# A change to a kernel

A Trainium2 kernel in raw Bass. Each change is traced through the code before it is run; then its result is given, and at the end why.

## The inputs

From the reference program:

~~~python
D_MODEL = 1024
BATCH = 1
SEQ = 256
DEPTH = 4
CHUNK = 64
N_MIXERS = 3
N_RET = (DEPTH + 2) // 3
N_CONV = (DEPTH + 1) // 3
N_SB = DEPTH // 3
RET_HEADS = 4
RET_DK = D_MODEL // RET_HEADS
RET_DV = 2 * D_MODEL // RET_HEADS
ROPE_BASE = 10000.0
CONV_WIDTH = 31
SB_HEADS = 16
SB_DH = D_MODEL // SB_HEADS
SB_BLOCK = 128
D_FF = 4 * D_MODEL
EPS = 1e-6
DEPTH_2 = 2
CONV_WIDTH_2 = D_MODEL
CONV_K = 3
POOL_WIDTH = D_MODEL
POOL_GROUPS = 4
POOL_WINDOWS = (2, 4, 8, 16)
N_HEADS = 16
N_KV_HEADS = 4
HEAD_DIM = D_MODEL // N_HEADS
WINDOW = 128
BLOCK = 128
N_BUCKETS = 32
MAX_DISTANCE = 128
N_BRANCHES = 3
D_FF_2 = -(-8 * D_MODEL // (3 * 256)) * 256
NEG_INF = -1e30
Q_WIDTH = N_HEADS * HEAD_DIM
KV_WIDTH = N_KV_HEADS * HEAD_DIM
IN_SIZES = (CONV_WIDTH_2, CONV_WIDTH_2, CONV_WIDTH_2, POOL_WIDTH, Q_WIDTH, KV_WIDTH, KV_WIDTH,
            D_MODEL, D_MODEL, D_MODEL)
IN_TOTAL = sum(IN_SIZES)
_drawn_inputs = setup_inputs
def setup_inputs(seed=0):
    out = dict(first_inputs(seed))
    for name, value in second_inputs(seed + 1).items():
        if name != "x":
            out[name + "_2"] = value
    return out
def setup_inputs(seed=0):
    import zlib
    import numpy as np
    out = dict(_drawn_inputs(seed))
    spreads = {}
    factors = {'ret_gn_b': 4.958,
     'conv_pw1_b': 7.506,
     'conv_dw_b': 3.756,
     'conv_ln_w': 3.452,
     'conv_ln_b': 7.954,
     'conv_pw2_b': 4.692,
     'sb_q_norm': 8.0,
     'sb_k_norm': 8.0,
     'pool_scale_2': 5.308,
     'attn_sink_2': 8.0,
     'g_ffn_2': 3.052,
     'g_final_2': 8.071,
     'rel_bias_2': 3.796}
    for name, (base, spread) in spreads.items():
        noise = np.random.default_rng([zlib.crc32(name.encode()), seed]).standard_normal(out[name].shape)
        drawn = base * np.exp(spread * noise) if base else spread * noise
        out[name] = __import__('jax').numpy.asarray(drawn.astype(out[name].dtype))
    for name, factor in factors.items():
        out[name] = (out[name] * factor).astype(out[name].dtype)
    return out
~~~

## The kernel

This version passes the check below. Parts that the changes do not touch are left out, as marked.

~~~python
import numpy as np
import concourse.bass as bass
from concourse import mybir
F32 = mybir.dt.float32
F32R = mybir.dt.float32r
ALU = mybir.AluOpType
WITH_SQRT, WITH_EXP_AND_LN, WITH_SILU = 3, 6, 18
ACT = mybir.ActivationFunctionType
AX = mybir.AxisListType
P = 128
D = 1024
SEQ = 256
# ... lines 13 to 16 left out
RET_HEADS, RET_DK, RET_DV, CHUNK = 4, 256, 512, 64
# ... lines 18 to 25 left out
FFN1_CHUNKS = 8
FFN2_CHUNKS = D_FF2 // 256
# ... lines 28 to 31 left out
    at, n = {}, 0
    for name, size in sizes:
        at[name] = n
        n += size
    return at, n
def constant_tables():
# ... lines 38 to 46 left out
    half = RET_DK // 2
    inv = (f(10000.0) ** (-np.arange(half, dtype=f) / f(half))).astype(f)
    ang = (np.arange(SEQ, dtype=f)[:, None] * inv[None, :]).astype(f)
    out["rope"] = np.concatenate(
        [a.reshape(2, P, half).transpose(1, 0, 2).reshape(P, -1) for a in (np.cos(ang), np.sin(ang))],
        axis=1).astype(f)
    before = s < t
# ... lines 54 to 57 left out
    for w in POOL_WINDOWS:
# ... lines 59 to 61 left out
        mats.append(m.reshape(2, P, SEQ).transpose(1, 0, 2).reshape(P, -1))
# ... lines 63 to 77 left out
def lay_out_weights(a):
    out = []
    def unit(*pieces):
        out.extend(piece.reshape(-1) for piece in pieces)
# ... lines 82 to 84 left out
    def cols(w, first, second=None):
        second = first + 256 if second is None else second
        unit(rows_on_partitions(w[:, first:first + 256]), rows_on_partitions(w[:, second:second + 256]))
    def tokens(w, first, second=None):
        second = first + 256 if second is None else second
        w = np.concatenate([w[:, first:first + 256], w[:, second:second + 256]], axis=1)
        unit(rows_on_partitions(w[:D // 2]), rows_on_partitions(w[D // 2:]))
    def rows(w):
# ... lines 93 to 99 left out
    def row_units(w):
        for i in range(0, w.shape[0], 512):
            rows(w[i:i + 512])
    def mlp1(i):
        for kind, t in ffn_order(FFN1_CHUNKS):
            if kind == "A":
                (tokens if t == 0 else cols)(a["ffn_w1"][i], 512 * t)
            else:
                rows(a["ffn_w2"][i][512 * t:512 * t + 512])
    def retention(j):
        w, wo = a["ret_w_in"][j], a["ret_w_out"][j]
        token_units(w[:, :2 * D])
        for h in range(RET_HEADS + 1):
# ... lines 113 to 115 left out
            if h > 0:
                rows(wo[RET_DV * (h - 1):RET_DV * h])
    def hybrid(j):
# ... lines 119 to 141 left out
        for kind, t in ffn_order(FFN2_CHUNKS):
            if kind == "A":
                (tokens if t == 0 else cols)(a["w_gu_2"][j], 256 * t, D_FF2 + 256 * t)
            else:
                rows(a["w_down_2"][j][256 * t:256 * t + 256])
# ... lines 147 to 154 left out
    for half in range(2):
        for part in range(3):
            tokens(w, D * part + 512 * half)
# ... lines 158 to 176 left out
def unit_widths():
    mlp1 = [UNIT] * (2 * FFN1_CHUNKS)
    mlp2 = [UNIT if kind == "A" else UNIT // 2 for kind, _ in ffn_order(FFN2_CHUNKS)]
# ... lines 180 to 182 left out
class Place:
# ... lines 184 to 192 left out
        self.row = 0
        self.it = None
        self.per = {}
# ... lines 196 to 207 left out
    def at(self, value, name, times=1, over=1):
        if self.it is None:
            return value
        return value + self.it * (self.per[name] * times // over)
    def due(self, name, n=1):
        assert self.it is None
# ... lines 214 to 216 left out
    before = S.counts()
    with engine.Fori(0, count) as it:
        S.it, S.per = it, per
        body()
    S.it = None
# ... lines 222 to 224 left out
def mlp_walk(engine, S, chunks, per, first, step, last):
    first()
    step(True)
    loops, rest = divmod(chunks - 2, 2)
    def body():
        step(False)
        step(False)
    repeat(engine, S, loops, per, body)
    if rest:
        step(False)
    last()
def build_program(nc, stream, columns, stacked_taps, u_rows, x_in, rows, tables, rel_bias, bias_rows, scratch, out):
# ... lines 237 to 241 left out
    with ctx:
        def sb(name, shape, dt=F32):
            return ctx.enter_context(nc.sbuf_tensor(name, shape, dt))
        def sem(name):
            return ctx.enter_context(nc.semaphore(name))
# ... lines 247 to 269 left out
        acc = ctx.enter_context(nc.psum_tensor("acc", [P, 2, D], F32))
# ... lines 271 to 274 left out
        piece_used = sem("piece_used")
# ... lines 276 to 305 left out
        added = sem("added")
        conv_gated = sem("conv_gated")
        mean_ready = sem("mean_ready")
        delta_ready = sem("delta_ready")
        centred = sem("centred")
        squared = sem("squared")
        normed = sem("normed")
        softplus_ready = sem("softplus_ready")
        weights_ready = sem("weights_ready")
        max_ready = sem("max_ready")
        exp_ready = sem("exp_ready")
        z_full = sem("z_full")
        z_drained = sem("z_drained")
        turned_full = sem("turned_full")
        turned_drained = sem("turned_drained")
        out_full = sem("out_full")
        out_drained = sem("out_drained")
        opened = sem("opened")
        x_full = sem("x_full")
        x_drained = sem("x_drained")
        y_full = sem("y_full")
        y_drained = sem("y_drained")
        bias_product = sem("bias_product")
        bias_vec = sem("bias_vec")
        vec = sem("vec")
        sca = sem("sca")
        x_in_place = [sem(f"x_in_place{a}") for a in range(2)]
        loaded = sem("loaded")
        cols_in = sem("cols_in")
        first_gain_in = sem("first_gain_in")
        quarter_in = [sem(f"quarter_in{i}") for i in range(2)]
        quarter_hi = sem("quarter_hi")
        quarter_lo = sem("quarter_lo")
        root_primed = sem("root_primed")
        table = sem("table")
        gn_rows = sem("gn_rows")
        bias_in = [sem(f"bias_in{i}") for i in range(2)]
        row_in = sem("row_in")
        three_hi = sem("three_hi")
        three_lo = sem("three_lo")
        zeroed = sem("zeroed")
# ... lines 347 to 352 stand in the diff
        def place_of(u, piece):
            return slice(piece * UNIT // 2, piece * UNIT // 2 + widths[u] // 2)
        def quarter(n):
            return slice(n * UNIT // 4, (n + 1) * UNIT // 4)
        def parts(u, piece, n):
            return [w[u % 2][:, place_of(u, piece)].rearrange("p (k n) -> p k n", n=n) for w in (w_hi, w_lo)]
        def colv(name, i, n=1):
            return cols[:, col_at[name] + i:col_at[name] + i + n]
        def four(s):
            return slice(4 * s, 4 * s + 4)
        def tiles(ap, t=SEQ):
            return ap.rearrange("p (k t) -> p k t", t=t)
        R_Q, R_K = tiles(work[:, 0:2048]), tiles(work[:, 2048:4096])
        R_DECAY = work[:, 4096:5632].rearrange("p (h t) -> p h t", h=RET_HEADS)
        R_COS, R_SIN = (work[:, a:a + 256].rearrange("p (a d) -> p a d", a=2) for a in (5632, 5888))
        R_GAIN = work[:, 6144:6656].rearrange("p (g d) -> p g d", g=2)
        R_V = work[:, 10240:12288].rearrange("p (b a d) -> p b a d", b=2, a=2)
        R_SG = work[:, 8192:10240].rearrange("p (b a d) -> p b a d", b=2, a=2)
        R_S = work[:, 7680:8064]
        R_GN = work[:, 12288:13312].rearrange("p (g d) -> p g d", g=2)
        R_N = work[:, 13312:14336].rearrange("p (a d) -> p a d", a=2)
        R_T = work[:, 14336:15360].rearrange("p (a d) -> p a d", a=2)
        R_ROT = work[:, 6656:7680].rearrange("p (a d) -> p a d", a=2)
        UW = SEQ + SHIFTS * STEPS - 1
        XW = SEQ + SHIFTS * (STEPS - 1)
        C_U = tiles(work[:, 0:KT * UW], UW)
        C_Y, C_SQ = tiles(work[:, 2304:4352]), tiles(work[:, 4352:6400])
        C_NEG, C_DELTA, C_DSQ = (val[:, 1, a:a + SEQ] for a in (256, 512, 768))
        C_GATE = tiles(gate[:].rearrange("p b n -> p (b n)"))
        C_MEAN = work[:, 6400:6528]
        C_M = work[:, 6528:6784]
        C_B = work[:, 6784:7808]
        C_T = tiles(work[:, 8192:8704])
        C_TAPS = work[:, 7808:8000].rearrange("p (n s) -> p n s", n=len(STACKED_TILES))
        C_EYE = work[:, 8064:8096]
        C_STAT = work[:, 10240:16384].rearrange("p (n b s c) -> p n b s c", n=len(STACKED_TILES), b=SHIFTS, s=STEPS)
        C_X = [region[:, SHIFTS * XW * i:SHIFTS * XW * (i + 1)].rearrange("p (b t) -> p b t", b=SHIFTS)
               for region, i in ((hid_both[:].rearrange("p h k t -> p (h k t)").bitcast(F32), 0),
                                 (hid_both[:].rearrange("p h k t -> p (h k t)").bitcast(F32), 1),
                                 (hid_both[:].rearrange("p h k t -> p (h k t)").bitcast(F32), 2),
                                 (val[:].rearrange("p b n -> p (b n)"), 0))]
# ... lines 394 to 420 left out
        def wide(n):
            return slice(512 * n, 512 * n + 512)
        B_HOT, B_REL, B_VEC = work[:, 15360:15872], work[:, 8064:8192], work[:, 15872:16384]
        TABLES_BIAS, TABLES_RET, TABLES_CONV, TABLES_SB, TABLES_SINK, TABLES_POOL = 6, (6, 15), 7, 11, (16, 18), (17, 19)
        CONV_FIRST = 16 + 2 * FFN1_CHUNKS
# ... lines 426 to 428 left out
        def _(sp):
            S = Place()
            def load():
# ... lines 432 to 434 left out
                for piece in range(2):
                    rows_n = P * n // D
                    row = S.at(S.row, "row")
                    src = stream[row:row + rows_n, :] if S.it is None else stream[bass.ds(row, rows_n), :]
# ... lines 439 to 450 left out
            def mlp(chunks, width):
                def step(first):
                    load()
                    load()
                mlp_walk(sp, S, chunks, {"u": 4, "row": 2 * P * (UNIT + width) // D}, load, step, load)
# ... lines 456 to 458 left out
            for piece in range(2):
                src = stream[2 * P * piece:2 * P * (piece + 1), :].rearrange("(p a) n -> p a n", a=2)
                sp.dma_start(raw[0][:, quarter(2 * piece)], src[:, 0, :]).then_inc(quarter_in[piece], 16)
                sp.dma_start(raw[0][:, quarter(2 * piece + 1)], src[:, 1, :]).then_inc(arrived[0][piece], 16)
# ... lines 463 to 468 left out
            for mixer_units in (14, 6, 8, 16):
                loads(mixer_units)
                mlp(FFN1_CHUNKS, UNIT)
            for layer in range(2):
# ... lines 473 to 475 left out
                mlp(FFN2_CHUNKS, UNIT // 2)
# ... lines 477 to 483 left out
        def _(pool):
# ... lines 485 to 494 left out
            def gain_row(chunks):
                S.c += chunks
                pool.wait_ge(act_lo_done, S.c - 1)
                fetch(val[:, S.c % 2, :], row_of(rows["gains"][S.due("gains") - 1, :]), gain_in)
# ... lines 499 to 502 left out
            def retention(j):
# ... lines 504 to 508 left out
                fetch(R_GAIN[:, 0, :], row_of(rows["ret_q_norm"][j, :]))
                fetch(R_GAIN[:, 1, :], row_of(rows["ret_k_norm"][j, :]))
                fetch(work[:, 4096:5632], tables["decay"])
                if j:
                    gain_row(FFN1_CHUNKS)
# ... lines 514 to 516 left out
                for h in range(RET_HEADS):
                    if h:
                        region_free()
                    fetch(R_GN[:, 0, :], row_of(rows["ret_gn_w"][j, RET_DV * h:RET_DV * (h + 1)]), gn_rows)
                    fetch(R_GN[:, 1, :], row_of(rows["ret_gn_b"][j, RET_DV * h:RET_DV * (h + 1)]), gn_rows)
# ... lines 522 to 551 left out
            fetch(C_B, row_of(rows["conv_pw2_b"][0, :]))
# ... lines 553 to 556 left out
            for part in range(4):
                hs = slice(4 * part, 4 * part + 4)
# ... lines 559 to 562 left out
            gain_row(FFN1_CHUNKS)
            stack_tiles()
            gain_row(4)
            region_free()
            fetch(S_MASK, tables["sb_mask"])
            fetch(S_TRI, tables["from_here"])
            fetch(S_GAIN[:, 0, :], row_of(rows["sb_q_norm"][0, :]))
            fetch(S_GAIN[:, 1, :], row_of(rows["sb_k_norm"][0, :]))
            zero(S_ONES, 1.0)
            gain_row(FFN1_CHUNKS)
            gain_row(2)
            retention(1)
            gain_row(4)
            region_free()
            fetch(ROW, row_of(rows["final_norm"]), row_in)
            pool.wait_ge(stored, 80)
            flat = scratch.rearrange("h t r -> h (t r)")
            for layer in range(2):
                if layer:
                    region_free()
                fetch(work[:, 15880:15912], row_of(rows["sink"][layer, :]))
                zero(H_U[:, :, 0:1])
                zero(H_U[:, :, SEQ + 1:SEQ + 2])
                def bias_tile(j):
                    for i in range(2):
                        h = 8 * (j // 4) + 4 * i + j % 4
                        fetch(H_BIAS[:, j % 2, i, :],
                              flat[h, 0:P * 511].rearrange("(t r) -> t r", r=511)[:, 127:511], bias_in[j % 2])
                bias_tile(0)
                bias_tile(1)
                gain_row(FFN2_CHUNKS if layer else FFN1_CHUNKS)
                for j in range(2, 8):
                    region_free()
                    bias_tile(j)
                region_free()
                fetch(work[:, 12296:14344], tables["pool"])
                gain_row(8)
            region_free()
            fetch(ROW, row_of(rows["g_final"]), row_in)
        @block.tensor
        def _(pe):
            S = Place()
            mm, tr = nc.tensor.matmul, nc.tensor.transpose
            row_norm_next = [False]
            halves = []
            def open_piece(piece, n):
                pe.wait_ge(lo_done, S.at(2 * S.u + 1 + piece, "u", 2))
                return parts(S.u, piece, n)
            def close(last, pieces=1):
                last.then_inc(piece_used, pieces)
            def open_pair():
                if S.p >= 2:
                    pe.wait_ge(drained[S.p % 2], S.at(S.p // 2, "p", 1, 2))
                S.p += 1
                return pair[(S.p - 1) % 2]
            def open_ring():
                if S.q >= 2:
                    pe.wait_ge(ring_drained[S.q % 2], S.q // 2)
                S.q += 1
                return acc[:, (S.q - 1) % 2, :]
            def await_drained(p):
                pe.wait_ge(drained[p % 2], p // 2 + 1)
            def await_chunks(n):
                S.c += n
                pe.wait_ge(act_lo_done, S.at(S.c, "c"))
            def three(o, a_hi, a_lo, b_hi, b_lo, start, stop):
                mm(o, a_hi, b_hi, start=start, stop=False)
                mm(o, a_hi, b_lo, start=False, stop=False)
                return mm(o, a_lo, b_hi, start=False, stop=stop)
            def unit_f(a_hi=act_hi, a_lo=act_lo, middle=None, quarters=None):
                o = open_pair()
                for piece in range(2):
                    h, l = open_piece(piece, 2 * P)
                    for n in range(2):
                        if n == 1 and quarters is not None:
                            quarters(piece)
                        b = (2 * piece + n) * SEQ
                        for k in range(KT):
                            last = three(o[:, b:b + SEQ], h[:, k, n * P:(n + 1) * P], l[:, k, n * P:(n + 1) * P],
                                         a_hi[:, k, :], a_lo[:, k, :], k == 0, k == KT - 1)
                    close(last)
                    if piece == 0 and middle is not None:
                        middle()
                S.u += 1
            def unit_both(both=act, quarter=None, middle=None, quarters=None):
                for piece in range(2):
                    o = open_pair()
                    h, l = open_piece(piece, 2 * P)
                    by_bank = quarters is None and (piece == 1 or quarter is None)
                    for k in range(KT if by_bank else 0):
                        for n in range(2):
                            mm(tiles(o[:, 512 * n:512 * n + 512]), h[:, k, n * P:(n + 1) * P], both[:, :, k, :],
                               start=k == 0, stop=False)
                        for n in range(2):
                            last = mm(o[:, 512 * n:512 * n + SEQ], l[:, k, n * P:(n + 1) * P], both[:, 0, k, :],
                                      start=False, stop=k == KT - 1)
                    for n in range(0 if by_bank else 2):
                        if (piece, n) == (0, 1) and quarter is not None:
                            quarter()
                        if n == 1 and quarters is not None:
                            quarters(piece)
                        b, cs = 512 * n, slice(n * P, (n + 1) * P)
                        for k in range(KT):
                            mm(tiles(o[:, b:b + 512]), h[:, k, cs], both[:, :, k, :], start=k == 0, stop=False)
                            last = mm(o[:, b:b + SEQ], l[:, k, cs], both[:, 0, k, :], start=False, stop=k == KT - 1)
                    close(last)
                    if piece == 0 and middle is not None:
                        middle()
                S.u += 1
            def unit_t(middle=None, quarters=None, by_half=False):
                o = open_pair()
                for piece in range(2):
                    h, l = open_piece(piece, 512)
                    for a in range(2):
                        if a == 1 and quarters is not None:
# ... lines 678 to 682 left out
                        if by_half and (piece, a) == (1, 0):
                            last.then_inc(token_half, 1)
                    close(last)
                    if piece == 0 and middle is not None:
                        middle()
                S.u += 1
            def keep_busy(m, n):
                for _ in range(n):
                    mm(IDLE, m, m, start=True, stop=True)
# ... lines 692 to 697 left out
            def first_half():
                halves[:] = [open_pair()]
                turn_half(0, 0)
                turn_half(0, 1)
            def first_unit(mode, turn_at=5, by_half=False):
                halves.append(open_pair())
                if mode == "F":
                    o = [acc[:, a, 0:512] for a in range(2)]
                else:
                    both = open_pair()
                    o = [both[:, 512 * a:512 * (a + 1)] for a in range(2)]
                pieces = []
                for a in range(2):
                    for k in range(KT):
                        if k % 4 == 0:
                            await_chunks(1)
                            if a == 0 and S.u == 0:
                                pe.wait_ge(quarter_lo, k // 4 + 1)
                                pieces.append(parts(0, k // 4, 512))
                            elif a == 0:
                                pieces.append(open_piece(k // 4, 512))
                        if a == 0 and S.u == 0 and k % 4 == 2:
                            pe.wait_ge(lo_done, k // 4 + 1)
                        h, l = pieces[k // 4]
                        last = three(o[a], act_hi[:, k, P * a:P * a + P],
                                     act_lo[:, k, P * a:P * a + P], h[:, k % 4, :], l[:, k % 4, :],
                                     k == 0, k == KT - 1)
                        if by_half and (a, k) == (0, KT - 1):
                            last.then_inc(token_half, 1)
                        if a == 0 and k in (turn_at, turn_at + 1):
                            turn_half(1, k - turn_at)
                close(last, 2)
                S.u += 1
                if mode == "F":
                    halves[:] = [open_pair()]
            def turn_first():
                pe.wait_ge(first_copied, S.due("first_copied"))
                transpose_into(halves[0], xs[:, 0, :].rearrange("p (a d) -> p a d", a=2))
            def unit_r(a_hi, a_lo, at, k_n, first, final, quarter=None, by_half=False, last_tile=None):
                def add(a, n, i, h, l):
# ... lines 738 to 744 stand in the diff
                            if (n, a) == (1, 1) and quarter is not None:
                                quarter()
                            if by_half and n == 0:
                                await_chunks(1)
                            for i in range(k_n):
                                last = add(a, n, i, h, l)
                        close(last)
                else:
                    pieces = []
                    for a in range(2):
                        if by_half:
                            await_chunks(1)
                        for n in range(2):
                            if a == 0:
                                pieces.append(open_piece(n, 512))
                            for i in range(k_n):
                                if (a, n, i) == (0, 0, 3) and last_tile is not None:
                                    last_tile()
                                last = add(a, n, i, *pieces[n])
                                if (a, n, i) == (1, 1, 0) and k_n == 4 and not row_norm_next[0]:
                                    first_half()
                            if (a, n) != (1, 1):
                                last.then_inc(acc_quarter, 1)
                    close(last, 2)
                S.u += 1
                if final and k_n != 4 and not row_norm_next[0]:
                    first_half()
            def transposes(src):
                transpose_into(open_pair(), src)
                return S.p - 1
            def transpose_into(o, src):
                for f in range(4):
                    for a in range(2):
                        last = tr(o[:, f * SEQ + P * a:f * SEQ + P * a + P], src[:, a, f * P:(f + 1) * P], ident[:])
                last.then_inc(pair_full, 1)
            def mul_b(k_n, first, final):
                await_chunks(1)
                unit_r(hid_hi, hid_lo, 4 * ((S.c - 1) % 2), k_n, first, final)
            def mlp1():
# ... lines 784 to 796 stand in the diff
                    pe.wait_ge(gated_ready, S.due("gated_ready"))
                    transposes(R_N)
                uses = []
                for i in range(4):
                    if i == 0:
                        first_unit("T", 3 if with_bias else 5, by_half=True)
                    else:
                        if i == 3 and with_bias:
                            pe.wait_ge(table, 16 * TABLES_BIAS)
                            pe.wait_ge(zeroed, 2)
                            mm(acc[:, 0, 0:512], B_REL, B_HOT, start=True, stop=True).then_inc(bias_product, 1)
                        unit_t(by_half=True)
                        pe.wait_ge(qk_ready, S.due("qk_ready"))
                        uses.append(transposes(R_ROT))
                def last_turn(piece):
                    if piece == 1:
                        pe.wait_ge(qk_ready, S.due("qk_ready"))
                        uses.append(transposes(R_ROT))
                for h in range(RET_HEADS + 1):
                    if h < RET_HEADS:
                        v_use = S.p
                        unit_t(quarters=last_turn if h == 0 else None, by_half=True)
                    if h == 0:
                        for use in uses:
                            await_drained(use)
                    elif h < RET_HEADS:
                        turn_gated()
                    if h < RET_HEADS:
                        o = open_pair()
                        for s in range(2):
                            to, frm = (slice(0, SEQ), slice(0, SEQ)) if s == 0 else (slice(SEQ, SEQ + P), slice(P, SEQ))
                            for f in (2 * h, 2 * h + 1):
                                last = mm(o[:, to], R_K[:, f, s * P:(s + 1) * P], R_Q[:, f, frm],
                                          start=f == 2 * h, stop=f == 2 * h + 1)
                        last.then_inc(pair_full, 1)
                        s_use = S.p - 1
                        unit_t()
                        await_drained(v_use)
                        await_drained(s_use)
                        o = open_pair()
                        mm(o[:, 0:512], R_S[:, 0:P], R_V[:, h % 2, 0, :], start=True, stop=True)
                        mm(o[:, 512:1024], R_S[:, P:2 * P], R_V[:, h % 2, 0, :], start=True, stop=False)
                        mm(o[:, 512:1024], R_S[:, 2 * P:3 * P], R_V[:, h % 2, 1, :], start=False, stop=True
                           ).then_inc(pair_full, 1)
                    if h > 0:
                        await_chunks(1)
                        unit_r(hid_hi, hid_lo, 4 * ((S.c - 1) % 2), 4, h == 1, h == RET_HEADS,
                               quarter=turn_gated if h == RET_HEADS - 1 else None)
            def conformer():
                def convolve(n):
# ... lines 847 to 849 left out
                    for g in range(STEPS):
                        for b in range(SHIFTS):
                            rows_b = slice(P // SHIFTS * b, P // SHIFTS * (b + 1))
                            last = mm(o[rows_b, 0:SEQ], C_STAT[:, n, b, g, :], C_X[n % 4][:, b, SHIFTS * g:SHIFTS * g + SEQ],
# ... lines 854 to 857 left out
                first_unit("F")
# ... lines 859 to 865 left out
                for k in (2, 3):
                    last = mm(o[:, 0:SEQ], C_MEAN, C_Y[:, k, :], start=k == 2, stop=k == 3)
# ... lines 868 to 871 left out
                mm(o[:, 0:SEQ], C_MEAN, C_T[:, 0, :], start=True, stop=False)
                mm(o[:, 512:512 + SEQ], C_MEAN, C_SQ[:, 0, :], start=True, stop=False)
                await_drained(uses[5])
                mm(o[:, 0:SEQ], C_MEAN, C_Y[:, 7, :], start=False, stop=True).then_inc(mean_ready, 1)
                pe.wait_ge(squared, 4)
                mm(o[:, 512:512 + SEQ], C_MEAN, C_SQ[:, 7, :], start=False, stop=True).then_inc(pair_full, 1)
                keep_busy(ident[:], 24)
                for i in range(2):
                    unit_r(act_hi, act_lo, 4 * i, 4, i == 0, i == 1, by_half=True)
            def stick_breaking():
                def open_for(name):
                    if name in S_X:
                        if S_X[name]:
                            pe.wait_ge(x_drained, S_X[name])
                        return acc[:, 0, :], x_full
                    if name in S_Y:
                        if S_Y[name]:
                            pe.wait_ge(y_drained, S_Y[name])
                        return acc[:, 1, :], y_full
                    return open_pair(), pair_full
                def turn(name, i):
# ... lines 893 to 899 left out
                def z(j):
# ... lines 901 to 903 left out
                    for i in range(2):
                        hs = slice(64 * i, 64 * i + 64)
                        mm(o[:, 512 * i:512 * i + SEQ], S_K[hs, j, 0:P], S_Q[hs, j, :], start=True, stop=True)
                    for i in range(2):
                        hs = slice(64 * i, 64 * i + 64)
                        last = mm(o[:, 512 * i + SEQ:512 * i + SEQ + P], S_K[hs, j, P:SEQ], S_Q[hs, j, P:SEQ],
                                  start=True, stop=True)
                    last.then_inc(full, 1)
                def suffix_sums(j):
                    pe.wait_ge(scores_ready, S.due("scores_ready"))
                    o, full = open_for(f"s{j}")
                    for i in range(2):
                        m, b = S_L[:, j % 4, i, :], 512 * i
                        mm(o[:, b:b + SEQ], S_TRI, m[:, 0:SEQ], start=True, stop=False)
                        mm(o[:, b + P:b + SEQ], S_ONES, m[:, SEQ:SEQ + P], start=False, stop=True)
                        last = mm(o[:, b + SEQ:b + SEQ + P], S_TRI, m[:, SEQ:SEQ + P], start=True, stop=True)
                    last.then_inc(full, 1)
                def outputs(j):
# ... lines 922 to 925 left out
                    for s in range(2):
                        for i in range(2):
                            w, vs = S_Z[:, j % 4, i, :], P * j + 64 * i
                            rows_i, cs = slice(64 * i, 64 * i + 64), slice(P * s, SEQ)
                            last = mm(o[rows_i, cs], S_V[:, s, vs:vs + 64], w[:, SEQ * s:SEQ + P * s],
                                      start=s == 0, stop=s == 1)
                    last.then_inc(full, 1)
                def projected(n, a, at=(0, 1, 2, 3)):
                    h, l = pieces[n]
                    for i in at:
                        last = three(acc[:, a, 512 * n:512 * (n + 1)], hid_hi[:, i, P * a:P * a + P],
                                     hid_lo[:, i, P * a:P * a + P], h[:, i, :], l[:, i, :], i == 0, False)
                    return last
                first_unit("T")
                unit_t(quarters=lambda piece: turn("q0", 0) if piece else None)
                unit_t(quarters=lambda piece: turn("k0", 1) if piece else None)
# ... lines 942 to 948 left out
                def second_k(piece):
# ... lines 950 to 952 left out
                    else:
                        turn("q1", 0)
# ... lines 955 to 957 left out
                unit_t(quarters=lambda piece: turn("k1", 1) if piece else outputs(3))
                v_uses.append(S.p - 1)
# ... lines 960 to 964 left out
                pieces = [open_piece(0, 512)]
# ... lines 966 to 968 left out
                close(projected(0, 1))
# ... lines 970 to 972 left out
                pieces.append(open_piece(1, 512))
# ... lines 974 to 980 left out
                close(projected(1, 1, (2, 3)))
# ... lines 982 to 984 left out
            def hybrid(layer):
                base = 8 * layer
                def unit_kv():
                    o = open_pair()
                    for piece in range(2):
                        h, l = open_piece(piece, 2 * P)
                        for n in range(2):
                            b, cs = 512 * piece + SEQ * n, slice(P * n, P * (n + 1))
                            for k in range(KT):
                                if piece == 0:
                                    ops = (h[:, k, cs], l[:, k, cs], act_hi[:, k, :], act_lo[:, k, :])
                                else:
                                    ops = (act_hi[:, k, cs], act_lo[:, k, cs], h[:, k, :], l[:, k, :])
                                last = three(o[:, b:b + SEQ], *ops, k == 0, k == KT - 1)
                        close(last)
                    S.u += 1
                def z(j):
# ... lines 1002 to 1006 left out
                    o = acc[:, 0, :]
                    for a in range(2):
                        for i in range(2):
                            b, hs = 512 * i + SEQ * a, slice(64 * i, 64 * i + 64)
                            last = mm(o[:, b:b + SEQ], H_Q[hs, j, P * a:P * a + P], H_K[hs, j // 4, :],
                                      start=True, stop=True)
                    last.then_inc(z_full, 1)
                def turn(j, outs):
# ... lines 1015 to 1019 left out
                    o = acc[:, 1, :]
# ... lines 1021 to 1026 left out
                def outputs(j, turns):
                    pe.wait_ge(turned_drained, base + turns)
                    pe.wait_ge(out_drained, base + j)
                    o = acc[:, 1, :]
                    for s in range(2):
                        for i in range(2):
                            hs, vs = slice(64 * i, 64 * i + 64), P * (j // 4) + 64 * i
                            last = mm(o[hs, 0:SEQ], H_V[:, s, vs:vs + 64], H_PT[:, j % 2, i, s, :],
# ... lines 1035 to 1041 left out
                def at_quarter(slot):
                    if slot - 1 in HEADS_AT:
                        j = HEADS_AT[slot - 1]
                        turn(j, sum(1 for s in HEADS_AT if s + 3 <= slot))
                first_unit("F")
                unit_both(quarter=turn_first)
# ... lines 1048 to 1062 left out
                for i in range(2):
                    o = open_pair()
                    for k in range(4 * i, 4 * i + 4):
                        b = (k % 4) * SEQ
                        for s, t0, t1, start, stop in ((0, 0, P - reach, True, True), (1, P - reach, SEQ, True, False),
                                                       (0, P - reach, P + reach, False, True)):
                            last = mm(o[:, b + t0:b + t1], H_UP[:, s, k * P:(k + 1) * P],
# ... lines 1070 to 1074 left out
                for i in range(2):
                    o = acc[:, i, :]
                    h, l = open_piece(i, 2 * P)
                    for n in range(4):
                        cs = slice((n % 2) * P, (n % 2 + 1) * P)
                        for k in (n // 2 * 2, n // 2 * 2 + 1):
                            last = three(o[:, n * SEQ:(n + 1) * SEQ], h[:, k, cs], l[:, k, cs],
                                         hid_hi[:, 4 * i + k, :], hid_lo[:, 4 * i + k, :], k % 2 == 0, k % 2 == 1)
                    close(last)
# ... lines 1084 to 1112 left out
        def _(act):
            S = Place()
            run = nc.scalar.activation
            def split_piece(v, piece):
                slot, part = v % 2, place_of(v, piece)
                act.wait_ge(arrived[slot][piece], S.at(16 * (v // 2 + 1), "u", 16, 2))
                if v >= 2:
                    act.wait_ge(piece_used, S.at(2 * (v - 2) + piece + 1, "u", 2))
# ... lines 1121 to 1126 left out
            def next_unit():
                ahead(S.u + 1)
                S.u += 1
                act.wait_ge(piece_used, S.at(2 * S.u, "u", 2))
# ... lines 1131 to 1137 left out
            def copy_first():
                run(xs[:, 0, :].rearrange("p (a d) -> p a d", a=2), acc[:, :, 0:512], ACT.Copy).then_inc(first_copied, 1)
# ... lines 1140 to 1157 left out
            def round_chunk(dst, src=None):
                if src is None:
# ... lines 1160 to 1163 left out
            def hid(k_n=4):
                at = 4 * (S.c % 2)
                return hid_hi[:, at:at + k_n, :]
# ... lines 1167 to 1190 left out
            def norm_first():
                def high(n):
                    act.wait_ge(arrived[0][n // 2] if n % 2 else quarter_in[n // 2], 16)
                    run(w_hi[0][:, quarter(n)], raw[0][:, quarter(n)], ACT.Copy).then_inc(
# ... lines 1195 to 1243 left out
            def piece_done(piece):
                act.wait_ge(piece_used, S.at(2 * S.u + piece + 1, "u", 2))
            def mlp1():
# ... lines 1247 to 1266 left out
                mlp_walk(act, S, FFN1_CHUNKS, {"u": 4, "split": 4, "p": 4, "c": 2, "v": 2}, first_a, make, last_b)
            def last_b():
                S.u += 1
            def mlp2():
# ... lines 1271 to 1295 left out
                mlp_walk(act, S, FFN2_CHUNKS, {"u": 4, "split": 4, "p": 4, "c": 2, "v": 4}, first_a, make, last_b)
            def retention():
# ... lines 1298 to 1304 left out
                def unit_end():
                    S.u += 1
                    act.wait_ge(piece_used, 2 * S.u)
                for i in range(4):
                    ahead(S.u + 1)
                    o, done, slot = use()
                    for a in range(2):
# ... lines 1312 to 1318 left out
                        for g in (2 * a, 2 * a + 1):
                            cs = slice(SEQ * g, SEQ * (g + 1))
                            last = run(gate[:, slot, cs], xs[:, i % 2, cs], ACT.Square, scale=RET_DK ** -0.5,
# ... lines 1322 to 1355 left out
            def conformer():
# ... lines 1357 to 1407 left out
                for i in range(2):
                    for a in range(2):
                        act.wait_ge(normed, S.due("normed"))
                        t = slice(P * a, P * (a + 1))
# ... lines 1412 to 1418 left out
            def stick_breaking():
                def unit_end():
                    S.u += 1
                    act.wait_ge(piece_used, 2 * S.u)
# ... lines 1423 to 1428 left out
                def take_v(half):
                    o, done, slot = unit_end()
                    run(S_V[:, :, 512 * half:512 * (half + 1)], o[:].rearrange("p (a d) -> p a d", a=2),
# ... lines 1432 to 1436 left out
                def turned(name):
                    act.wait_ge(x_full, S_X[name] + 1)
                    o, done = acc[:, 0, :], x_drained
# ... lines 1440 to 1518 left out
            def hybrid(layer):
# ... lines 1520 to 1527 left out
                def turned(j):
# ... lines 1529 to 1531 left out
                    run(H_PT[:, j % 2, :, :, :], acc[:, 1, :].rearrange("p (h a t) -> p h a t", h=2, a=2),
# ... lines 1533 to 1536 left out
                def low_unit(dst, between=None):
                    due = S.split == S.u + 1
                    for piece in range(2):
# ... lines 1540 to 1543 left out
                        if piece == 0 and between is not None:
# ... lines 1545 to 1561 left out
                for slot in range(14):
                    if slot % 2 == 0 and slot:
                        f = slot // 2 - 1
                        S.u += 1
                        act.wait_ge(piece_used, 2 * S.u)
# ... lines 1567 to 1650 left out
        def _(dve):
# ... lines 1652 to 1664 left out
            def next_unit():
                ahead(S.u + 1)
                S.u += 1
                dve.wait_ge(piece_used, S.at(2 * S.u, "u", 2))
# ... lines 1669 to 1690 left out
            def rest_chunk(hi, lo, src=None):
                if src is None:
# ... lines 1693 to 1697 left out
            def rest_hid(at, k_n=4):
                rest_chunk(hid_hi[:, at:at + k_n, :], hid_lo[:, at:at + k_n, :])
# ... lines 1700 to 1714 left out
            def residual(a, n):
                if (a, n) == (1, 1):
                    dve.wait_ge(piece_used, 2 * S.u)
                else:
                    dve.wait_ge(acc_quarter, S.due("acc_quarter"))
                tt(x[:, a, wide(n)], acc[:, a, wide(n)], x[:, a, wide(n)], ALU.add).then_inc(x_ready, 1)
# ... lines 1721 to 1732 left out
            def norm_first():
                def low(a, g):
                    ts_ = slice(P * a, P * (a + 1))
                    rest_chunk(act_hi[:, four(g), ts_], act_lo[:, four(g), ts_], tiles(val[:, g, wide(a)], P))
                def rest(n):
                    dve.wait_ge(hi_done if n % 2 else quarter_hi, n // 2 + 1)
                    tt(w_lo[0][:, quarter(n)], raw[0][:, quarter(n)], w_hi[0][:, quarter(n)].bitcast(F32),
# ... lines 1740 to 1769 left out
            def norm(row=False, short=False):
# ... lines 1771 to 1775 left out
                def lows(a):
                    o, done, _ = use()
                    for g in range(2):
                        ts_ = slice(P * a, P * (a + 1))
# ... lines 1780 to 1821 left out
            def mlp1():
# ... lines 1823 to 1829 left out
                def make(first):
                    at = S.c % 2
                    for piece in range(2):
                        if not first:
                            split_piece(S.u + 1, piece)
                        part = slice(512 * piece, 512 * (piece + 1))
# ... lines 1836 to 1847 left out
                mlp_walk(dve, S, FFN1_CHUNKS, {"u": 4, "split": 4, "p": 4, "c": 2, "v": 2, "g": 4}, first_a, make, last_b)
            def mlp2():
# ... lines 1850 to 1879 left out
                mlp_walk(dve, S, FFN2_CHUNKS, {"u": 4, "split": 4, "p": 4, "c": 2, "v": 4, "g": 6}, first_a, make, last_b)
            def retention(layer):
                def halves(ap, h):
                    return ap.rearrange("p a (g h d) -> p a g h d", g=2, h=2)[:, :, :, h, :]
                def rotate(i, turned_use):
# ... lines 1885 to 1887 left out
                    for g in range(4):
                        a, cs = g // 2, slice(SEQ * (g % 2), SEQ * (g % 2 + 1))
                        last = stt(R_N[:, a, cs], xs[:, i % 2, SEQ * g:SEQ * (g + 1)], rstd[:, g:g + 1], gain,
# ... lines 1891 to 1913 left out
                if layer == 0:
                    dve.wait_ge(bias_product, 1)
                    copy(B_VEC, acc[:, 0, 0:512]).then_inc(bias_vec, 1)
                for h in range(RET_HEADS + 1):
# ... lines 1918 to 1922 left out
                    else:
                        o, done = fetch_pair()
                        half = four(S.c % 2)
                        if h < RET_HEADS:
                            copy(val[:, S.c % 2, :], o[:]).then_inc(done, 1)
                            rest_chunk(hid_hi[:, half, :], hid_lo[:, half, :])
                        else:
                            rest_chunk(hid_hi[:, half, :], hid_lo[:, half, :], tiles(o[:]))
# ... lines 1931 to 1966 left out
                    if h > 0:
                        if h < RET_HEADS - 1:
                            ahead(S.u + 1)
                        elif h < RET_HEADS:
                            split_piece(S.split, 0)
                        S.u += 1
            def conformer(layer):
# ... lines 1974 to 1994 left out
                def gated(i):
# ... lines 1996 to 2002 left out
                    two = slice(2 * i, 2 * i + 2)
# ... lines 2004 to 2047 left out
                def half(i, a):
                    y = C_Y[:, four(i), P * a:P * (a + 1)]
                    t = slice(P * a, P * (a + 1))
# ... lines 2051 to 2056 left out
                def rest(i, a):
                    t = slice(P * a, P * (a + 1))
# ... lines 2059 to 2061 left out
                half(0, 0)
                dve.wait_ge(rstd_ready, S.seen["rstd_ready"])
                nc.vector.memset(small[:, 121:122], 0.0).then_inc(done, 1)
                half(0, 1)
                rest(0, 0)
                half(1, 0)
                rest(0, 1)
                half(1, 1)
# ... lines 2070 to 2075 left out
            def stick_breaking(layer):
                dve.wait_ge(table, 16 * TABLES_SB)
                def banks(name):
                    if name in S_X:
                        dve.wait_ge(x_full, S_X[name] + 1)
                        return acc[:, 0, :], x_drained
                    if name in S_Y:
                        dve.wait_ge(y_full, S_Y[name] + 1)
                        return acc[:, 1, :], y_drained
# ... lines 2085 to 2186 left out
            def hybrid(layer):
# ... lines 2188 to 2206 left out
                def scores(j):
# ... lines 2208 to 2212 left out
                    o = acc[:, 0, :].rearrange("p (h a s) -> p h a s", h=2, a=2)
# ... lines 2214 to 2232 left out
                def outputs(j):
                    dve.wait_ge(out_full, base + j + 1)
                    copy(val[:, S.c % 2, SEQ * (j % 4):SEQ * (j % 4 + 1)], acc[:, 1, 0:SEQ]).then_inc(out_drained, 1)
                def join_unit(dst, behind=None, between=None):
                    due = S.split == S.u + 1
                    for piece in range(2):
                        if due:
                            split_piece(S.u + 1, piece)
                        part = slice(512 * piece, 512 * (piece + 1))
                        join(dst[:, part], dst[:, part])
                        await_drained(S.p - 1)
                        if behind is not None:
                            behind(part)
                        if piece == 0 and between is not None:
# ... lines 2247 to 2252 left out
                def scaled_pool(i, dst):
                    for n in range(4):
                        cs = slice(SEQ * n, SEQ * (n + 1))
                        last = stt(dst[:, cs], acc[:, i, cs], colv(f"pool_scale{layer}", 4 * i + n), H_SIGP[:, i, cs],
# ... lines 2257 to 2316 left out
                for i in range(2):
                    dve.wait_ge(piece_used, 2 * S.u - 1 + i)
# ... lines 2319 to 2381 left out
def kernel(**inputs):
# ... lines 2383 to 2388 left out
        array = np.ascontiguousarray(array)
        arrays[name] = array
        return nc.dram_tensor(name, array.shape, mybir.dt.from_np(array.dtype), kind="ExternalInput").ap()
    order = [h for j in range(8) for h in (8 * (j // 4) + j % 4,) * 2 + (8 * (j // 4) + 4 + j % 4,) * 2]
    rows = {k: given(k, a[k]) for k in ("ret_q_norm", "ret_k_norm", "ret_gn_w", "ret_gn_b", "conv_pw2_b",
                                        "sb_q_norm", "sb_k_norm", "final_norm")}
    rows["gains"] = given("gains", np.stack(
        [a["norm_ffn"][0]] + [a[k][i] for i in (1, 2, 3) for k in ("norm_mix", "norm_ffn")]
        + [a[k][i] for i in range(2) for k in ("g_mix_2", "g_ffn_2")]))
    rows["g_final"] = given("g_final", a["g_final_2"])
    rows["sink"] = given("sink", a["attn_sink_2"][:, order])
# ... lines 2400 to 2404 left out
    build_program(nc, given("weights", lay_out_weights(a)), given("columns", lay_out_columns(a)),
                  given("stacked_taps", lay_out_stacked_taps(a)), u_rows,
                  given("x_in", a["x"][0]), rows, tables, given("rel_bias", a["rel_bias_2"]), bias_rows, scratch,
# ... lines 2408 to 2410 left out
~~~

## The check

Each version is built for the chip and then run in the instruction-level simulator with its race detector on. The run must end, and the outputs must be finite and agree with the reference within bounds. A version can fail by a data race, a semaphore race, a deadlock, NaN or inf, wrong values, a read of memory that it has not written, or a refusal by the build. The simulator fills memory that was never written with NaN and refuses most reads of bytes that still belong to an earlier tile.

## Change 1, to the kernel above

~~~diff
--- before.py
+++ after.py
@@ -347,6 +347,7 @@
         warm_in = sem("warm_in")
         stored = sem("stored")
         released = sem("released")
+        half_rows = sem("half_rows")
         WARM = hid_both[:, 0, 0, 0:P].bitcast(F32)
         IDLE = acc[:, 1, 512:512 + P]
         block = ctx.enter_context(nc.Block())
@@ -738,7 +739,31 @@
                     cs = slice(n * 512, n * 512 + 512)
                     return three(acc[:, a, cs], a_hi[:, at + i, P * a:P * a + P], a_lo[:, at + i, P * a:P * a + P],
                                  h[:, i, :], l[:, i, :], first and i == 0, final and i == k_n - 1)
-                if not final:
+                if not final and not by_half and quarter is None:
+                    pieces = []
+                    for turn in range(2):
+                        for n in range(2):
+                            if turn == 0:
+                                pieces.append(open_piece(n, 512))
+                            h, l = pieces[n]
+                            if turn == 0 and not first:
+                                pe.wait_ge(piece_used, S.at(2 * (S.u - 1) + n + 1, "u", 2))
+                            if turn == 1:
+                                pe.wait_ge(half_rows, S.at(S.g - 1 + n, "g"))
+                            cs = slice(n * 512, n * 512 + 512)
+                            for i in range(k_n):
+                                for x_, w_ in ((a_hi, h), (a_hi, l), (a_lo, h)):
+                                    for half in range(2):
+                                        a = half ^ turn
+                                        rows = slice(64 * half, 64 * half + 64)
+                                        last = mm(acc[:, a, cs], x_[rows, at + i, P * a:P * a + P], w_[rows, i, :],
+                                                  start=first and turn == 0 and i == 0 and x_ is a_hi and w_ is h, stop=False)
+                            if turn == 0:
+                                last.then_inc(half_rows, 1)
+                                S.g += 1
+                            else:
+                                close(last)
+                elif not final:
                     for n in range(2):
                         h, l = open_piece(n, 512)
                         for a in range(2):
@@ -784,13 +809,13 @@
                 def step(first):
                     unit_both(quarter=turn_first if first else None)
                     mul_b(4, first, False)
-                mlp_walk(pe, S, FFN1_CHUNKS, {"u": 4, "p": 4, "c": 2}, lambda: first_unit("F"), step,
+                mlp_walk(pe, S, FFN1_CHUNKS, {"u": 4, "p": 4, "c": 2, "g": 4}, lambda: first_unit("F"), step,
                          lambda: mul_b(4, False, True))
             def mlp2():
                 def step(first):
                     unit_both(quarter=turn_first if first else None)
                     mul_b(2, first, False)
-                mlp_walk(pe, S, FFN2_CHUNKS, {"u": 4, "p": 4, "c": 2}, lambda: first_unit("F"), step,
+                mlp_walk(pe, S, FFN2_CHUNKS, {"u": 4, "p": 4, "c": 2, "g": 4}, lambda: first_unit("F"), step,
                          lambda: mul_b(2, False, True))
             def retention(with_bias):
                 def turn_gated():
~~~

### Trace

1. The hunks, in order.
   - Hunk 1 adds the semaphore `half_rows`.
   - Hunk 2 gives `unit_r` a new branch for calls that are not final, not `by_half` and have no `quarter`. Contraction is cut into partitions 0:64 and 64:128, over `acc[:, a, cs]` (four banks), `hid_hi`/`hid_lo` (or the operand passed), and `w_hi`/`w_lo` pieces. It uses `piece_used`, `lo_done`, `half_rows` and `S.g`. The old branch becomes `elif not final`.
   - Hunk 3 adds `"g": 4` to the PE walks in `mlp1` and `mlp2`.

2. Are all products formed? `a = half ^ turn`. Turn 0 gives (half 0, a 0) and (half 1, a 1). Turn 1 gives (half 0, a 1) and (half 1, a 0). Each `acc[:, a, cs]` therefore receives rows 0:64 and rows 64:128 once, for every `i` and for the three pairs hi·hi, hi·lo and lo·hi that `three` forms. The sum is complete, with only the order of fp32 addition altered.

3. Flags. `start=first and turn == 0 and i == 0 and x_ is a_hi and w_ is h` is true once per (n, a): at n=0 for a=0 and a=1, and the same at n=1. The objects in the tuple are the same `a_hi` and `h`, so the identity tests hold. `acc` is `[P, 2, D]` F32, and each 512-column slice is one 2 KiB bank. The Trainium skill's PSUM page says `first_mm` clears a bank's bits over the quadrants written. Each bank is started once, before its other products, and M=128 covers all quadrants. Turn 1 has no start and accumulates. `stop=False` is what the old non-final path passed.

4. Row tiles in one bank. The skill's PSUM page warns that two TensorE writes from different row tiles into one bank at the same time collide. Within turn 0 at n=0, row tile 0 writes bank (a0, n0) and row tile 64 writes bank (a1, n0), which are different banks. Turn 0 at n=1 uses the two n1 banks. Turn 1 at n=0 swaps tiles on the n0 banks, so it must wait for turn 0 at n=0.

5. That wait: `pe.wait_ge(half_rows, S.at(S.g - 1 + n, "g"))`. With `S.g` at 0 on entry, turn 0 at n=0 increments to 1, then n=1 to 2, and `S.g` is 2. Turn 1 at n=0 waits for 1 and at n=1 waits for 2. Next call: entry 2, exit 4, waits for 3 and 4. The increment is on the last matmul, row tile 64. The matmul on tile 0 was issued just before it, and the skill's TensorE page says matmuls finish in program order, so one increment covers both tiles.

6. Inside the runtime loop, `body` has two steps, each with one non-final `mul_b`, so `S.g` grows by 2·2 = 4, equal to `"g": 4`. Trip `it` adds `4*it` to the wait. In `mlp1`, 8 chunks give step(True), three trips and no rest, so seven non-final units and 14 increments. In `mlp2`, 11 chunks give step(True), four trips and one rest step: ten units, 20 increments. On the middle trip it=1 of the first `mlp1`, with base g after step(True) called G, the first step waits for G+4+1 and G+4+2, while G+4 increments came earlier. The counts agree. The class body of `Place` is left out, but the vector engine's walk already names "g", so the counter exists there.

7. Between units: does turn 0 of a later unit meet turn 1 of the earlier one? Turn 1 wrote bank (a0, n0) from tile 64; turn 0 writes it from tile 0. The guard is `pe.wait_ge(piece_used, S.at(2 * (S.u - 1) + n + 1, "u", 2))`. Take B at unit u=4 in the first layer of some walk: the preceding `unit_both` is u=3, whose pieces bring `piece_used` to 7 and 8. The waits are 2·3+0+1 = 7 and 8. The earlier B is u=2, with totals 5 and 6, so both of its closes precede. Per loop trip units grow by 4 and the wait by 8. Both values were issued before the wait, so PE cannot block itself. In `retention` at h=2 the preceding unit is the second `unit_t`, and the same arithmetic holds.

8. A first unit has no such wait. In the MLP, `first_unit("F")` wrote `acc[:, a, 0:512]` with full-height matmuls, and `unit_both(quarter=turn_first)` waits on `first_copied` before `mul_b`. That covers the n0 banks. The n1 banks were last read by `residual`, which precedes the norm feeding this unit. In `retention` h=1 follows a whole head of units; bank visiting order n0 then n1 is unchanged.

9. A row-tiled unit followed by a full-height one: in the MLP, `last()` runs `mul_b(…, False, True)` right after the last step, and its full K=128 matmuls write banks last written by tiles 0 and 64. No semaphore orders them: `await_chunks(1)` and `open_piece` follow the A unit. Can they overlap? A full-height matmul needs all row groups, including both halves, and matmuls start and finish in program order. Moreover bank (a0, n0) was finished before the whole n=1 group of turn 1. On bank (a0, n1), the final unit's n0 products come between. The swap hazard concerns disjoint row tiles, which this pair is not. Whether the detector reads it more strictly is not shown; a small risk stays.

10. Piece release. `close(last)` now comes in turn 1, so piece 0 is released only after `open_piece(1, 512)` passed. Could piece 1's split wait for piece 0's release in the same unit? `split_piece` waits on `2 * (v - 2) + piece + 1`, two units back. The MLP `make` splits both pieces of `S.u + 1` during the A unit. The retention line `split_piece(S.split, 0)` applies at h=3, which has `quarter=turn_gated` and keeps the old path. The total per unit is still two, in order n=0 then n=1. No cycle appears.

11. Operand legality. `x_[rows, at + i, P * a:P * a + P]` has 64 partitions starting at 0 or 64, and `w_[rows, i, :]` has the same rows and 512 columns. The output is 128 partitions in one bank. The skill allows row tile starts at 0/32/64/96. `z` in `stick_breaking` already takes 64-row slices. For `mlp2`, `k_n` is 2 and a piece holds two k-slices, so `i` stays in range. The local name `rows` shadows the dictionary only inside `unit_r`, where nothing reads the dictionary; `add` does not use it.

12. Remaining callers in `hybrid` are left out; a call there that is not final, not `by_half` and has no `quarter` also takes the new path with the same counters, outside a loop. The conformer call has `by_half=True`, so it is unchanged.

13. Weighing: sums, flags, counts and releases close. The riskiest access is turn 1's write by the opposite row tile into a bank just written, and `pe.wait_ge(half_rows, S.at(S.g - 1 + n, "g"))` closes it, with the `piece_used` wait closing the next unit. The full-height unit of step 9 is the main open point; its matmuls need all row groups, so the pair is not one of disjoint row tiles, and it likely passes. The forecast is a pass.

Verdict before the run: it passes the check (chance of passing: 75 in 100).

### Result

The version passed the check. It also gave the right result on a Trainium2 chip.

## Why change 1 passed

A near version failed with a data race:

~~~text
PsumBankConflict: PSUM bank conflict (core 0): PE WRITE(acc) and the earlier PE WRITE(acc) both use PSUM bank 2, partitions 0-31, and nothing orders them: the earlier instruction is PE instruction #1643 and engine PE is only synchronized with PE instructions through #1587. PSUM collision: two Tensor Engine matmuls from different row tiles (stationary operands at SBUF partitions 64 and 0, tiling mode 64x128) write the same PSUM bank quadrant (partitions 0-127 and 0-127) without ordering. The PE array runs different row tiles of one tiling mode concurrently; on trn2 this is NRT error 1004 (PSUM_COLLISION) at 4 or more fp32 columns per matmul and silently wrong sums at 1-2 columns.
[cut]
~~~

From that version to this one:

~~~diff
--- before.py
+++ after.py
@@ -606,5 +606,4 @@
             mm, tr = nc.tensor.matmul, nc.tensor.transpose
             row_norm_next = [False]
-            phases = [0]
             halves = []
             def open_piece(piece, n):
@@ -749,7 +748,7 @@
                             h, l = pieces[n]
                             if turn == 0 and not first:
-                                pe.wait_ge(piece_used, 2 * (S.u - 1) + n + 1)
+                                pe.wait_ge(piece_used, S.at(2 * (S.u - 1) + n + 1, "u", 2))
                             if turn == 1:
-                                pe.wait_ge(half_rows, phases[0] - 1 + n)
+                                pe.wait_ge(half_rows, S.at(S.g - 1 + n, "g"))
                             cs = slice(n * 512, n * 512 + 512)
                             for i in range(k_n):
@@ -762,5 +761,5 @@
                             if turn == 0:
                                 last.then_inc(half_rows, 1)
-                                phases[0] += 1
+                                S.g += 1
                             else:
                                 close(last)
@@ -811,5 +810,5 @@
                     unit_both(quarter=turn_first if first else None)
                     mul_b(4, first, False)
-                mlp_walk(pe, S, FFN1_CHUNKS, {"u": 4, "p": 4, "c": 2}, lambda: first_unit("F"), step,
+                mlp_walk(pe, S, FFN1_CHUNKS, {"u": 4, "p": 4, "c": 2, "g": 4}, lambda: first_unit("F"), step,
                          lambda: mul_b(4, False, True))
             def mlp2():
@@ -817,5 +816,5 @@
                     unit_both(quarter=turn_first if first else None)
                     mul_b(2, first, False)
-                mlp_walk(pe, S, FFN2_CHUNKS, {"u": 4, "p": 4, "c": 2}, lambda: first_unit("F"), step,
+                mlp_walk(pe, S, FFN2_CHUNKS, {"u": 4, "p": 4, "c": 2, "g": 4}, lambda: first_unit("F"), step,
                          lambda: mul_b(2, False, True))
             def retention(with_bias):
~~~

The break could come most easily inside the runtime loop. Turn 1 writes each `acc` bank from the opposite row tile to turn 0. The Trainium skill's PSUM page says different row tiles may not access one bank at once and that software must order them. The message states the same rule.

`mlp_walk` traces its loop body once, so each wait must grow with the trip. Here `S.at(S.g - 1 + n, "g")` with `"g": 4` matches two non-final units of two increments each. `S.at(2 * (S.u - 1) + n + 1, "u", 2)` grows by 8 for four units of two closes. The first orders turn 1 after turn 0; the second orders a unit's turn 0 after the previous row-tiled unit's turn 1, by waiting for the closes of the unit between them.

The near version waited for `phases[0] - 1 + n` and `2 * (S.u - 1) + n + 1`, fixed numbers. From the second trip they are already met and order nothing. Its message fits: tiles 64 and 0 write bank 2, with PE synchronized only through #1587 while the earlier write is #1643. Which of the two stale waits gave the reported pair is not named; likely it was a later loop trip. The near version on a chip: not run.

The trace in hindsight. The forecast was right. Steps 6 and 7 decided it: they recount both loop-scaled waits, and 4 per trip for `half_rows` and 8 for `piece_used` agree with the code.

Step 10 is false in part: "splits both pieces of `S.u + 1` during the A unit". The printed vector-engine `make` does so under `if not first`, so not on the first step. The release order still held.

The open doubt of step 9, full-height matmuls after row-tiled ones, is settled for the checker by the simulator pass; the chip run separately gave the right result. Step 6's existence of `g` in `Place` and step 12's `hybrid` callers rested on left-out lines.

To carry over. When matmuls are split into row tiles that take turns on one PSUM bank inside a runtime loop, check that each wait separating the tiles advances per trip by exactly the increments made in a trip, both between turns and between units.
